# A change to a kernel

A Trainium2 kernel in raw Bass. Each change is traced through the code before it is run; then its result is given, and at the end why.

## The inputs

From the reference program:

~~~python
D_MODEL = 1024
BATCH = 1
SEQ = 512
DEPTH = 1
D_MIX = D_MODEL
D_ATTN = D_MIX // 2
N_ATTN_HEADS = 8
HEAD_DIM = D_ATTN // N_ATTN_HEADS
D_CONV = D_MIX - D_ATTN
CONV_WIDTH = 31
Q_BLOCK = 128
D_IN_PROJ = 3 * D_ATTN + N_ATTN_HEADS + 2 * D_CONV
N_KEYS = 128
N_EXPERTS = N_KEYS * N_KEYS
PEER_HEADS = 8
PEER_QUERY_DIM = 256
PEER_HALF = PEER_QUERY_DIM // 2
PEER_TOPK = 16
PEER_CHUNK = 128
D_PLE = 256
EPS = 1e-6
LN_EPS = 1e-5
kernel_name = "hymba_fox_conformer_peer_layer"
_drawn_inputs = setup_inputs
def setup_inputs(seed: int = 0) -> dict:
    key = jax.random.key(seed)
    ks = jax.random.split(key, 24)
    f32 = jnp.float32
    nrm = lambda k, shape, sc: jax.random.normal(k, shape, f32) * sc
    gain = lambda k, shape: 1.0 + 0.05 * jax.random.normal(k, shape, f32)
    L = DEPTH
    return {
        "x": nrm(ks[0], (BATCH, SEQ, D_MODEL), 1.0),
        "p": nrm(ks[1], (DEPTH, BATCH, SEQ, D_PLE), 1.0),
        "ln_mix": gain(ks[2], (L, D_MODEL)),
        "w_in": nrm(ks[3], (L, D_MODEL, D_IN_PROJ), D_MODEL ** -0.5),
        "b_fgate": 2.0 + 0.5 * jax.random.normal(ks[4], (L, N_ATTN_HEADS), f32),
        "q_norm": gain(ks[5], (L, HEAD_DIM)),
        "k_norm": gain(ks[6], (L, HEAD_DIM)),
        "conv_w": nrm(ks[7], (L, CONV_WIDTH, 1, D_CONV), CONV_WIDTH ** -0.5),
        "conv_b": nrm(ks[8], (L, D_CONV), 0.02),
        "conv_ln_g": gain(ks[9], (L, D_CONV)),
        "conv_ln_b": nrm(ks[10], (L, D_CONV), 0.02),
        "attn_out_norm": gain(ks[11], (L, D_ATTN)),
        "conv_out_norm": gain(ks[12], (L, D_CONV)),
        "w_out": nrm(ks[13], (L, D_MIX, D_MODEL), D_MIX ** -0.5),
        "ln_ffn": gain(ks[14], (L, D_MODEL)),
        "w_peer_q": nrm(ks[15], (L, D_MODEL, PEER_HEADS * PEER_QUERY_DIM), D_MODEL ** -0.5),
        "sub_keys1": nrm(ks[16], (L, N_KEYS, PEER_HALF), PEER_HALF ** -0.5),
        "sub_keys2": nrm(ks[17], (L, N_KEYS, PEER_HALF), PEER_HALF ** -0.5),
        "expert_u": nrm(ks[18], (L, N_EXPERTS, D_MODEL), D_MODEL ** -0.5),
        "expert_v": nrm(ks[19], (L, N_EXPERTS, D_MODEL), PEER_HEADS ** -0.5),
        "ln_pl": gain(ks[20], (L, D_MODEL)),
        "w_pl_gate": nrm(ks[21], (L, D_MODEL, D_MODEL), D_MODEL ** -0.5),
        "w_pl_proj": nrm(ks[22], (L, D_PLE, D_MODEL), D_PLE ** -0.5),
    }
def setup_inputs(seed=0):
    import zlib
    import numpy as np
    out = dict(_drawn_inputs(seed))
    spreads = {}
    factors = {'conv_ln_b': 3.472, 'ln_pl': 8.0}
    for name, (base, spread) in spreads.items():
        noise = np.random.default_rng([zlib.crc32(name.encode()), seed]).standard_normal(out[name].shape)
        drawn = base * np.exp(spread * noise) if base else spread * noise
        out[name] = __import__('jax').numpy.asarray(drawn.astype(out[name].dtype))
    for name, factor in factors.items():
        out[name] = (out[name] * factor).astype(out[name].dtype)
    return out
~~~

## The kernel

This version passes the check below. Parts that the changes do not touch are left out, as marked.

~~~python
from contextlib import ExitStack
import concourse.bass as bass
from concourse import mybir
from concourse.alu_op_type import AluOpType as ALU
F32, F32R, BF16, U32 = mybir.dt.float32, mybir.dt.float32r, mybir.dt.bfloat16, mybir.dt.uint32
ACT = mybir.ActivationFunctionType
AX = mybir.AxisListType
P = 128
D = 1024
S = 512
TT = S // P
KC = D // P
DA = 512
CC = DA // P
H = 8
DH = DA // H
CW = 31
PH = 8
TOP = 16
NK = 128
PLE = 256
EPS, LN_EPS = 1e-6, 1e-5
NEG = -1e38
PROJ = 0
GLU = PROJ + PLE // P
FG = GLU + 2 * CC
QK = FG + 1
VV = QK + 2 * CC
WO = VV + CC
PQ = WO + KC
EU = PQ + 2 * PH
EV = EU + NK
GA = EV + NK
END = GA + KC
RING = 4
LEAD = 3
STEP = 16
CLEAD = 2
CHUNK = 32
GT = 4
GW = GT * CHUNK
UT = 4
UNITS = P // UT
UCHUNK = CHUNK // UT
URING = 4
C_LNMIX, C_LNFFN, C_LNPL, C_YG = 0, KC, 2 * KC, 3 * KC
C_QN = 4 * KC
C_KN = C_QN + 1
C_BF = C_KN + 1
C_CB = C_BF + 1
C_CW = C_CB + CC
C_END = C_CW + CC * CW
N_CONSTS = 26
def slot(s):
    return s % RING
def hybrid_layer(nc, x, pT, stream, cols, rows, keysT, out, act_dram, gate_dram):
    ctx = ExitStack()
    with ctx:
        def sb(name, shape, dt=F32):
            return ctx.enter_context(nc.sbuf_tensor(name, shape, dt))
        def sem(name):
            return ctx.enter_context(nc.semaphore(name))
        xs = sb("xs", [P, TT, D])
# ... lines 64 to 67 left out
        ahi = sb("ahi", [P, KC, S], F32R)
        alo = sb("alo", [P, KC, S], F32R)
        colc = sb("colc", [P, C_END])
        ident = sb("ident", [P, P])
        iota = sb("iota", [P, P])
        epsc = sb("epsc", [P, 2])
        qgain = sb("qgain", [P, 1])
        ss = sb("ss", [P, 4, TT, 2])
        ms = sb("ms", [P, 4, TT, 2])
        sd = sb("sd", [P, 4, TT, 2])
        rs = sb("rs", [P, 4, TT, 2])
        diag = sb("diag", [P, TT, 2, P])
        xf = sb("xf", [P, 2, S])
        junk = sb("junk", [P, D])
        ps = ctx.enter_context(nc.psum_tensor("ps", [P, 8, S], F32))
        front = ctx.enter_context(ExitStack())
        def fb(name, shape, dt=F32):
            return front.enter_context(nc.sbuf_tensor(name, shape, dt))
# ... lines 86 to 105 left out
        with ExitStack() as only_projection:
            def ob(name, shape, dt=F32):
                return only_projection.enter_context(nc.sbuf_tensor(name, shape, dt))
# ... lines 109 to 112 left out
        with ExitStack() as before_attention:
            def ob(name, shape, dt=F32):
                return before_attention.enter_context(nc.sbuf_tensor(name, shape, dt))
# ... lines 116 to 129 left out
        def eb(name, shape, dt=F32):
            return peer.enter_context(nc.sbuf_tensor(name, shape, dt))
# ... lines 132 to 138 left out
        def rb(name, shape, dt=F32):
            return route.enter_context(nc.sbuf_tensor(name, shape, dt))
# ... lines 141 to 158 left out
        def rb(name, shape, dt=F32):
            return gates.enter_context(nc.sbuf_tensor(name, shape, dt))
# ... lines 161 to 183 left out
        qgain_done = sem("qgain_done")
        hi_done, lo_done = sem("hi_done"), sem("lo_done")
        mm_done = sem("mm_done")
        p_hi_done, p_lo_done = sem("p_hi_done"), sem("p_lo_done")
        pp_act, pp_dve = sem("pp_act"), sem("pp_dve")
        NORMS = ("x", "y", "h1", "h2")
        sq_done = {n: sem("sq_" + n) for n in NORMS}
        ms_done = {n: sem("ms_" + n) for n in NORMS}
        sd_done = {n: sem("sd_" + n) for n in NORMS}
        rs_done = {n: sem("rs_" + n) for n in NORMS}
        diag_done = {n: sem("diag_" + n) for n in NORMS}
        tr_done = {n: sem("tr_" + n) for n in NORMS}
        xf_done = {n: sem("xf_" + n) for n in NORMS}
        nhi_done = {n: sem("nhi_" + n) for n in NORMS}
        nlo_done = {n: sem("nlo_" + n) for n in NORMS}
        sig_done, glu_done, conv_done = sem("sig_done"), sem("glu_done"), sem("conv_done")
# ... lines 200 to 204 left out
        logits, max_done, exp_done, pT_tr, pT_done, o_done, rden_done, att_done = (
            sem(n) for n in ("logits", "max_done", "exp_done", "pT_tr", "pT_done", "o_done", "rden_done",
                             "att_done"))
# ... lines 208 to 210 left out
        h1_done, h2_done = sem("h1_done"), sem("h2_done")
# ... lines 212 to 225 left out
        def wait(e, sm, value, g=None, per=STEP):
            e.wait_ge(sm, value if g is None else g * per + value)
        def turn(n, g, per=STEP):
            return n if g is None else g * per + n
        def split_hi(act, s, g=None):
            if s >= END:
                return
            wait(act, w_in[slot(s)], 16 * (s // RING + 1), g, 16 * STEP // RING)
            if s >= RING:
                wait(act, mm_done, s - RING + 1, g)
            act.activation(whi[:, slot(s)], raw[:, slot(s)], ACT.Copy).then_inc(hi_done, 1)
        def split_lo(dve, s, g=None):
            if s >= END:
                return
            wait(dve, hi_done, s + 1, g)
            dve.tensor_tensor(wlo[:, slot(s)], raw[:, slot(s)], whi[:, slot(s)], ALU.subtract).then_inc(lo_done, 1)
        def u_tile(pe, s, bank, g=None):
            wait(pe, lo_done, s + 1, g)
            wh = whi[:, slot(s)].rearrange("p (k c) -> p k c", k=KC)
            wl = wlo[:, slot(s)].rearrange("p (k c) -> p k c", k=KC)
            for k in range(KC):
                pe.matmul(ps[:, bank], wl[:, k], ahi[:, k], start=(k == 0), stop=False)
                pe.matmul(ps[:, bank], wh[:, k], alo[:, k], start=False, stop=False)
                last = pe.matmul(ps[:, bank], wh[:, k], ahi[:, k], start=False, stop=(k == KC - 1))
            last.then_inc(mm_done, 1)
        def v_tile(pe, s, a_hi, a_lo, first, final, g=None):
            wait(pe, lo_done, s + 1, g)
            for t in ((1, 2, 3, 0) if s == EV and first else range(TT)):
                if s == EV and first and t == 0:
                    pe.wait_ge(u_free, 2 * PH + NK)
                tok = slice(t * P, (t + 1) * P)
                for n, (a, w) in enumerate(((a_lo, whi), (a_hi, wlo), (a_hi, whi))):
                    for half in range(2):
                        last = pe.matmul(ps[:, 2 * t + half], a[:, tok], w[:, slot(s), half * S:(half + 1) * S],
                                         start=(first and n == 0), stop=(final and n == 2))
            last.then_inc(mm_done, 1)
        def norm_src(name, t, g):
            if name == "y":
                return (att, yc)[g][:, t]
            return xs[:, t]
        def groups(name):
            return 2 if name == "y" else 1
        def width(name):
            return D // groups(name)
        def norm_act_squares(act, name, t):
            n = NORMS.index(name)
            for g in range(groups(name)):
                act.activation(junk[:, g * width(name):(g + 1) * width(name)], norm_src(name, t, g), ACT.Square,
                               accum_out=ss[:, n, t, g:g + 1]).then_inc(sq_done[name], 1)
        def norm_act_root(act, name, t):
            n, G = NORMS.index(name), groups(name)
            act.wait_ge(ms_done[name], t + 1)
            act.activation(sd[:, n, t, :G], ms[:, n, t, :G], ACT.Sqrt).then_inc(sd_done[name], 1)
        def norm_dve_mean(dve, name, t):
            n, G = NORMS.index(name), groups(name)
            dve.wait_ge(sq_done[name], G * (t + 1))
            dve.tensor_scalar(ms[:, n, t, :G], ss[:, n, t, :G], 1.0 / width(name), EPS, ALU.mult,
                              ALU.add).then_inc(ms_done[name], 1)
        def norm_dve_diag(dve, name, t):
            n, G = NORMS.index(name), groups(name)
            dve.wait_ge(sd_done[name], t + 1)
            dve.reciprocal(rs[:, n, t, :G], sd[:, n, t, :G]).then_inc(rs_done[name], 1)
            dve.wait_ge(rs_done[name], t + 1)
            for g in range(G):
                dve.tensor_scalar(diag[:, t, g], ident[:], rs[:, n, t, g:g + 1], None,
                                  ALU.mult).then_inc(diag_done[name], 1)
        def norm_pe(pe, name, t):
            G = groups(name)
            for b in range(2):
                g = b if G == 2 else 0
                pe.wait_ge(diag_done[name], G * t + g + 1)
                for c in range(4):
                    col = c if G == 2 else 4 * b + c
                    last = pe.matmul(ps[:, 2 * t + b, c * P:(c + 1) * P],
                                     norm_src(name, t, g)[:, col * P:(col + 1) * P], diag[:, t, g],
                                     start=True, stop=True)
                last.then_inc(tr_done[name], 1)
        GAIN = {"x": C_LNMIX, "y": C_YG, "h1": C_LNFFN, "h2": C_LNPL}
        def norm_dst(buf, t, b):
            return buf[:, 4 * b:4 * b + 4, t * P:(t + 1) * P]
        def norm_dve_gain(dve, name, n):
            t, b = n // 2, n % 2
            dve.wait_ge(tr_done[name], n + 1)
            if n >= 2:
                dve.wait_ge(nlo_done[name], n - 1)
            g0 = GAIN[name] + 4 * b
            dve.tensor_tensor(xf[:, n % 2].rearrange("p (c t) -> p c t", c=4),
                              ps[:, n].rearrange("p (c t) -> p c t", c=4),
                              colc[:, g0:g0 + 4].unsqueeze(2).broadcast_to([P, 4, P]),
                              ALU.mult).then_inc(xf_done[name], 1)
        def norm_act_hi(act, name, n):
            act.wait_ge(xf_done[name], n + 1)
            act.activation(norm_dst(ahi, n // 2, n % 2), xf[:, n % 2].rearrange("p (c t) -> p c t", c=4),
                           ACT.Copy).then_inc(nhi_done[name], 1)
        def norm_dve_lo(dve, name, n):
            dve.wait_ge(nhi_done[name], n + 1)
            dve.tensor_tensor(norm_dst(alo, n // 2, n % 2), xf[:, n % 2].rearrange("p (c t) -> p c t", c=4),
                              norm_dst(ahi, n // 2, n % 2), ALU.subtract).then_inc(nlo_done[name], 1)
        def norm_dve_split(dve, name):
            for n in range(2 * TT + 1):
                if n < 2 * TT:
                    norm_dve_gain(dve, name, n)
                if n >= 1:
                    norm_dve_lo(dve, name, n - 1)
        LN_AT = 20
        HEADS = [(q, h) for q in range(TT) for h in range(H)]
        def units(j):
            return [(j - 4) * 4 + i for i in range(4)] if 4 <= j < 4 + UNITS // 4 else []
        block = ctx.enter_context(nc.Block())
        @block.sync
        def _(sp):
            def load(s, g=None):
                if s >= END:
                    return
                if s >= RING:
                    wait(sp, lo_done, s - RING + 1, g)
                sp.dma_start(raw[:, slot(s)], stream[turn(s, g)]).then_inc(w_in[slot(s)], 16)
            sp.dma_start(p_raw[:], pT).then_inc(p_in, 16)
            load(0)
            load(1)
            for t in range(TT):
                sp.dma_start(xs[:, t], x[t * P:(t + 1) * P, :]).then_inc(x_in[t], 16)
            sp.dma_start(colc[:], cols).then_inc(col_in, 16)
            sp.dma_start(lnrows[:], rows).then_inc(row_in, 16)
            for s in range(2, EU):
                load(s)
                if s == WO + 3:
                    sp.wait_ge(nlo_done["y"], 2 * TT)
                    sp.dma_start(kT[:], keysT).then_inc(key_in, 16)
            with sp.Fori(0, NK // STEP) as g:
                for j in range(STEP):
                    load(EU + j, g)
            def load_group(n, g=None):
                b = n % 2
                if g is None:
                    h_src, g_src = act_dram[GT * n:GT * n + GT], gate_dram[:, :, n * GW:(n + 1) * GW]
                else:
                    h_src = act_dram[bass.ds(g * STEP + GT * n, GT)]
                    g_src = gate_dram[:, :, bass.ds(g * (STEP * CHUNK) + n * GW, GW)]
                sp.dma_start(hq[:, b], h_src.rearrange("a p t -> p a t")).then_inc(hq_in[b], 16)
                sp.dma_start(gq[:, b], g_src.rearrange("c p n -> p c n")).then_inc(gq_in[b], 16)
            for s in range(EV, EV + RING - 1):
                load(s)
# ... lines 369 to 399 left out
            def step(ins):
                ins.then_inc(consts, 1)
                n[0] += 1
                if n[0] < N_CONSTS:
                    pool.wait_ge(consts, n[0])
# ... lines 405 to 436 left out
        def _(act):
            def v_copy(n):
                act.wait_ge(v_tr, n + 1)
                act.activation(vt[:, :, n * P:(n + 1) * P], ps[:, 4 + n % 2].rearrange("p (t c) -> p t c", t=TT),
                               ACT.Copy).then_inc(vt_done, 1)
            act.wait_ge(p_in, 16)
            act.activation(p_hi[:], p_raw[:], ACT.Copy).then_inc(p_hi_done, 1)
            for s in range(2):
                split_hi(act, s)
            for t in range(TT):
                act.wait_ge(x_in[t], 16)
                if t >= 1:
                    act.wait_ge(sq_done["x"], t)
                norm_act_squares(act, "x", t)
            for t in range(TT):
                norm_act_root(act, "x", t)
            for s in range(2, RING):
                split_hi(act, s)
            act.wait_ge(mm_done, PROJ + 2)
            for b in range(4):
                act.activation(pp[:, b // 2, (b % 2) * S:(b % 2 + 1) * S], ps[:, b], ACT.Copy).then_inc(pp_act, 1)
            for s in range(RING, GLU + LEAD):
                split_hi(act, s)
            act.wait_ge(col_in, 16)
            for n in range(2 * TT):
                norm_act_hi(act, "x", n)
            act.wait_ge(consts, N_CONSTS)
            for s in range(GLU, WO):
                split_hi(act, s + LEAD)
                if s < FG:
                    if (s - GLU) % 2 == 0:
                        c = (s - GLU) // 2
                        act.wait_ge(mm_done, s + 1)
                        if c >= 2:
                            act.wait_ge(glu_done, c - 1)
                        act.activation(sig[:, c % 2], ps[:, 0], ACT.Sigmoid).then_inc(sig_done, 1)
                elif s == FG:
                    act.wait_ge(mm_done, s + 1)
                    act.activation(fz[:, 0], ps[0:H, 0], ACT.Identity,
                                   bias=colc[0:H, C_BF:C_BF + 1]).then_inc(f_act, 1)
                    act.wait_ge(f_act, 1)
                    act.activation(fz[:, 1], fz[:, 0], ACT.Abs).then_inc(f_act, 1)
# ... lines 479 to 502 left out
            for i in range(len(HEADS) + 1):
# ... lines 504 to 512 left out
                if i < len(HEADS):
# ... lines 514 to 518 left out
                    act.activation(pr[:, i % 3, :n], ps[:, 2 + i % 2, :n], ACT.Exp, bias=nmax[:, i:i + 1],
                                   accum_out=den[:, i:i + 1]).then_inc(exp_done, 1)
                if i >= 1:
                    q, h = HEADS[i - 1]
# ... lines 523 to 525 left out
                        act.wait_ge(o_done, i - 2)
                    act.activation(pT_sb[:, (i - 1) % 2, :n], ps[:, 4 + (i - 1) % 2, :n],
                                   ACT.Copy).then_inc(pT_done, 1)
            for t in range(TT):
                act.wait_ge(att_done, 2 * t + 2)
                act.wait_ge(yc_done, t + 1)
                if t >= 1:
                    act.wait_ge(sq_done["y"], 2 * t)
                norm_act_squares(act, "y", t)
            for t in range(TT):
                norm_act_root(act, "y", t)
            act.wait_ge(mm_done, WO)
            for n in range(2 * TT):
                norm_act_hi(act, "y", n)
            for s in range(WO, WO + KC):
                split_hi(act, s + LEAD)
            for t in range(TT):
                act.wait_ge(h1_done, t + 1)
                if t >= 1:
                    act.wait_ge(sq_done["h1"], t)
                norm_act_squares(act, "h1", t)
            for t in range(TT):
                norm_act_root(act, "h1", t)
            for n in range(2 * TT):
                norm_act_hi(act, "h1", n)
            for s in range(PQ, EU + 1):
                n = s - PQ
                if s < EU:
                    split_hi(act, s + LEAD)
                    act.wait_ge(mm_done, s + 1)
                    if n >= 2:
                        act.wait_ge(sc_mm, n - 1)
                    act.activation(qp[:, n % 2], ps[:, s % 2], ACT.Copy).then_inc(u_free, 1)
                if n >= 1:
                    act.wait_ge(sc_mm, n)
                    act.activation(sc[:, :, (n - 1) * NK:n * NK],
                                   ps[:, 2 + (n - 1) % 2].rearrange("p (t k) -> p t k", t=TT),
                                   ACT.Copy).then_inc(sc_done, 1)
            def gelu(n, g=None):
                wait(act, mm_done, EU + n + 1, g)
                if n >= RING:
                    wait(act, h_stored[n % RING], 16 * (n // RING), g, 16 * STEP // RING)
                act.activation(hout[:, n % RING], ps[:, (EU + n) % 2], ACT.Gelu_apprx_tanh).then_inc(u_free, 1)
                wait(act, u_free, 2 * PH + n + 1, g)
                act.dma_start(act_dram[turn(n, g)], hout[:, n % RING]).then_inc(h_stored[n % RING], 16)
            def routing_turn(it, g=None):
                if it >= 1:
                    wait(act, st_used, it, g, 1)
                act.activation(st[:], sc[:, turn(it, g, 1)].rearrange("p (h k) -> p h k", k=NK),
                               ACT.Copy).then_inc(st_done, 1)
                for j in range(STEP):
                    split_hi(act, EU + it * STEP + j + LEAD, g)
                    gelu(it * STEP + j, g)
                wait(act, vd_done, it + 1, g, 1)
                act.activation(vd[:], vd[:], ACT.Exp).then_inc(vexp_done, 1)
# ... lines 581 to 616 left out
            def coef_hi(m, g=None):
                if m >= NK:
                    return
                wait(act, cf_done, m + 1, g)
                if m >= 4:
                    wait(act, mm_done, EV + m - 3, g)
                act.activation(chi[:, m % 4], cf[:, m % 2], ACT.Copy).then_inc(chi_done, 1)
            def expert_v_turn(it, g=None):
                for j in range(STEP):
                    split_hi(act, EV + it * STEP + j + LEAD, g)
                    coef_hi(it * STEP + j + CLEAD, g)
# ... lines 628 to 632 left out
            with act.Fori(0, NK // STEP - 2) as g:
                expert_v_turn(1, g)
            expert_v_turn(NK // STEP - 1)
            for t in range(TT):
                act.wait_ge(h2_done, t + 1)
                if t >= 1:
                    act.wait_ge(sq_done["h2"], t)
                norm_act_squares(act, "h2", t)
            for t in range(TT):
                norm_act_root(act, "h2", t)
            for n in range(2 * TT):
                norm_act_hi(act, "h2", n)
            for s in range(GA, END):
                split_hi(act, s + LEAD)
            act.wait_ge(mm_done, END)
            for n in range(2 * TT):
                if n >= 2:
                    act.wait_ge(ov_done, n - 1)
                act.activation(sg[:, n % 2], ps[:, n], ACT.Sigmoid).then_inc(sg_done, 1)
        @block.vector
        def _(dve):
            dve.wait_ge(p_hi_done, 1)
            dve.tensor_tensor(p_lo[:], p_raw[:], p_hi[:], ALU.subtract).then_inc(p_lo_done, 1)
            for s in range(2):
                split_lo(dve, s)
# ... lines 658 to 662 left out
            for s in range(2, RING):
                split_lo(dve, s)
            dve.wait_ge(mm_done, PROJ + 2)
            for b in range(4, 8):
                dve.tensor_copy(pp[:, b // 2, (b % 2) * S:(b % 2 + 1) * S], ps[:, b]).then_inc(pp_dve, 1)
            for s in range(RING, GLU + LEAD):
                split_lo(dve, s)
            dve.wait_ge(col_in, 16)
            dve.tensor_scalar(qgain[:], colc[:, C_QN:C_QN + 1], DH ** -0.5, None, ALU.mult).then_inc(qgain_done, 1)
            norm_dve_split(dve, "x")
            conv = [0]
            def conv_taps(count, channels):
                for _ in range(count):
                    n = conv[0]
                    if n >= channels * CW:
                        return
                    conv[0] += 1
                    c, w = n // CW, n % CW
                    src = glu[:, c, w:w + S]
                    tap = colc[:, C_CW + c * CW + w:C_CW + c * CW + w + 1]
                    if w == 0:
                        dve.wait_ge(glu_done, c + 1)
                        dve.tensor_scalar(cy[:, c], src, tap, colc[:, C_CB + c:C_CB + c + 1], ALU.mult,
                                          ALU.add).then_inc(conv_done, 1)
                    else:
                        dve.wait_ge(conv_done, n)
                        dve.scalar_tensor_tensor(cy[:, c], src, tap, cy[:, c], ALU.mult,
                                                 ALU.add).then_inc(conv_done, 1)
# ... lines 691 to 701 left out
            def qk_norm(n):
                dve.wait_ge(qk_rms, n + 1)
                dve.wait_ge(qgain_done, 1)
                gain = colc[:, C_KN:C_KN + 1] if n % 2 else qgain[:]
                dve.scalar_tensor_tensor(qk[:, n], qk[:, n], gain, ps[:, 2 + n % 2], ALU.mult,
                                         ALU.mult).then_inc(qk_done, 1)
# ... lines 708 to 735 left out
            def heads_out(q, b):
                k, hs = 2 * q + b, slice(q * H + 4 * b, q * H + 4 * b + 4)
                dve.wait_ge(exp_done, hs.stop)
                dve.reciprocal(rden[:, hs], den[:, hs]).then_inc(rden_done, 1)
                dve.wait_ge(rden_done, k + 1)
                dve.wait_ge(o_done, hs.stop)
                dve.tensor_tensor(att[:, q, 4 * b * DH:4 * (b + 1) * DH].rearrange("p (h d) -> p h d", h=4),
                                  ps[:, 6 + b, 0:4 * DH].rearrange("p (h d) -> p h d", h=4),
                                  rden[:, hs].unsqueeze(2).broadcast_to([P, 4, DH]),
                                  ALU.mult).then_inc(att_done, 1)
            def ln_center(t):
                dve.wait_ge(cy_tr, t + 1)
                dve.bn_stats(bn[:, t], ps[:, t % 2]).then_inc(ln_stat, 1)
                dve.wait_ge(ln_stat, t + 1)
                dve.bn_aggr(mv[:, t], bn[:, t]).then_inc(ln_mean, 1)
                dve.wait_ge(ln_mean, t + 1)
                dve.tensor_scalar(yc[:, t], ps[:, t % 2], mv[:, t, 0:1], None, ALU.subtract).then_inc(ln_sub, 1)
            def ln_scale(t):
                if t == 0:
                    dve.wait_ge(lsd_done, 1)
                    dve.reciprocal(lrs[:], lsd[:]).then_inc(lrs_done, 1)
                    dve.wait_ge(lrs_done, 1)
                    dve.wait_ge(row_in, 16)
                dve.scalar_tensor_tensor(yc[:, t], yc[:, t], lrs[:, t:t + 1], lnrows[:, 0], ALU.mult,
                                         ALU.mult).then_inc(ln_gain, 1)
                dve.wait_ge(ln_gain, t + 1)
                dve.tensor_tensor(yc[:, t], yc[:, t], lnrows[:, 1], ALU.add).then_inc(ln_out, 1)
            def swish(t):
                dve.wait_ge(csg_done, t + 1)
                dve.tensor_tensor(yc[:, t], yc[:, t], csg[:, t % 2], ALU.mult).then_inc(yc_done, 1)
# ... lines 766 to 784 left out
                norm_dve_mean(dve, "y", t)
            for t in range(TT):
                norm_dve_diag(dve, "y", t)
            norm_dve_split(dve, "y")
            for s in range(WO, WO + KC):
                split_lo(dve, s + LEAD)
            dve.wait_ge(mm_done, WO + KC)
            for t in range(TT):
                dve.tensor_tensor(xs[:, t].rearrange("p (b n) -> p b n", b=2), ps[:, 2 * t:2 * t + 2],
                                  xs[:, t].rearrange("p (b n) -> p b n", b=2), ALU.add).then_inc(h1_done, 1)
            for t in range(TT):
                norm_dve_mean(dve, "h1", t)
            for t in range(TT):
                norm_dve_diag(dve, "h1", t)
            norm_dve_split(dve, "h1")
            for s in range(PQ, EU):
                split_lo(dve, s + LEAD)
            dve.wait_ge(sc_done, 2 * PH)
            def routing_turn(it, g=None):
                n = [0]
                def step(ins):
                    n[0] += 1
                    ins.then_inc(rt_a, 1)
                    return n[0]
                def need(k):
                    dve.wait_ge(rt_a, k)
# ... lines 811 to 822 left out
                def candidates(h0):
                    shape = [P, PH // 2, TOP, TOP]
                    return step(dve.tensor_tensor(
                        cand[:], v16[:, h0:h0 + 4, 0].unsqueeze(3).broadcast_to(shape),
                        v16[:, h0:h0 + 4, 1].unsqueeze(2).broadcast_to(shape), ALU.add))
# ... lines 828 to 890 left out
                def step(k, ins):
                    ins.then_inc(parts_done, 1)
                    wait(dve, parts_done, 6 * it + k, g, 6)
# ... lines 894 to 918 left out
            def gate_turn(it, g=None):
                for j in range(STEP):
                    split_lo(dve, EU + (TT + it) * STEP + j + LEAD, g)
                    if j == 3:
                        key_and_gate_parts(it, g)
                    for u in units(j + 1):
                        one_hot_rows(u, it, g)
# ... lines 926 to 928 left out
            def coef(m):
                b, e = (m // GT) % 2, m % GT
                return (hq[:, b, e].rearrange("p (c t) -> p c t", c=S // CHUNK),
                        gq[:, b, :, e * CHUNK:(e + 1) * CHUNK])
# ... lines 933 to 944 left out
            def coef_lo(m, g=None):
                if m >= NK:
                    return
                wait(dve, chi_done, m + 1, g)
                dve.tensor_tensor(clo[:, m % 4], cf[:, m % 2], chi[:, m % 4], ALU.subtract).then_inc(clo_done, 1)
            def expert_v_turn(it, g=None):
                for j in range(STEP):
                    split_lo(dve, EV + it * STEP + j + LEAD, g)
                    coef_make(it * STEP + j + CLEAD, g)
                    coef_lo(it * STEP + j + CLEAD, g)
# ... lines 955 to 960 left out
            with dve.Fori(0, NK // STEP - 2) as g:
                expert_v_turn(1, g)
            expert_v_turn(NK // STEP - 1)
            dve.wait_ge(mm_done, GA)
            for t in range(TT):
                dve.tensor_tensor(xs[:, t].rearrange("p (b n) -> p b n", b=2), ps[:, 2 * t:2 * t + 2],
                                  xs[:, t].rearrange("p (b n) -> p b n", b=2), ALU.add).then_inc(h2_done, 1)
            for t in range(TT):
                norm_dve_mean(dve, "h2", t)
            for t in range(TT):
                norm_dve_diag(dve, "h2", t)
            norm_dve_split(dve, "h2")
            for s in range(GA, END):
                split_lo(dve, s + LEAD)
            for n in range(2 * TT):
                t, half = n // 2, n % 2
                part = slice(half * S, (half + 1) * S)
                dve.wait_ge(sg_done, n + 1)
                dve.tensor_tensor(sg[:, n % 2], sg[:, n % 2], pp[:, t, part], ALU.mult).then_inc(sgp_pre, 1)
                dve.wait_ge(sgp_pre, n + 1)
                if n >= 4:
                    dve.wait_ge(out_done[n % 4], 16 * (n // 4))
                dve.tensor_tensor(ov[:, n % 4], sg[:, n % 2], xs[:, t, part], ALU.add).then_inc(ov_done, 1)
        @block.tensor
        def _(pe):
# ... lines 986 to 989 left out
            pe.wait_ge(pp_dve, 4)
            for t in range(TT):
                norm_pe(pe, "x", t)
            pe.wait_ge(nlo_done["x"], 2 * TT)
            def qk_squares(n):
                pe.wait_ge(sqk_done, n + 1)
                pe.matmul(ps[0:2 * H, 2], blk[:, n], sq[:, n % 2], start=(n == 0),
                          stop=(n == 2 * CC - 1)).then_inc(qk_sum, 1)
            def qk_spread(n):
                pe.wait_ge(r3_done, 6)
                if n == 0:
                    pe.wait_ge(rt_done, 1)
                if n >= 2:
                    pe.wait_ge(qk_done, n - 1)
                pe.matmul(ps[:, 2 + n % 2], selq[:, n], r3[:], start=True, stop=True).then_inc(qk_rms, 1)
            def v_transpose(n):
                pe.wait_ge(vT_done, n + 1)
                if n >= 2:
                    pe.wait_ge(vt_done, n - 1)
                for t in range(TT):
                    last = pe.transpose(ps[:, 4 + n % 2, t * P:(t + 1) * P], vT[:, n % 2, t * P:(t + 1) * P], ident[:])
                last.then_inc(v_tr, 1)
# ... lines 1012 to 1037 left out
            def att_logits(i):
                q, h = HEADS[i]
                n, rows_h = (q + 1) * P, slice((h % 2) * DH, (h % 2 + 1) * DH)
                bank = ps[:, 2 + i % 2]
                if i >= 2:
                    pe.wait_ge(exp_done, i - 1)
                pe.matmul(bank[:, :n], qk[rows_h, 2 * (h // 2), q * P:(q + 1) * P], qk[rows_h, 2 * (h // 2) + 1, :n],
                          start=True, stop=False)
                pe.matmul(bank[:, :n], self_[:, h], f3[:, :n], start=False, stop=False)
                pe.matmul(bank[:, n - P:n], identb[:], negmask[:], start=False, stop=True).then_inc(logits, 1)
            def att_transpose(i):
                q, h = HEADS[i]
                pe.wait_ge(exp_done, i + 1)
                if i >= 2:
                    pe.wait_ge(pT_done, i - 1)
                for k in range(q + 1):
                    last = pe.transpose(ps[:, 4 + i % 2, k * P:(k + 1) * P], pr[:, i % 3, k * P:(k + 1) * P], ident[:])
                last.then_inc(pT_tr, 1)
# ... lines 1056 to 1068 left out
            for i in range(len(HEADS) + 2):
# ... lines 1070 to 1075 left out
                if LN_AT <= i < LN_AT + TT:
# ... lines 1077 to 1080 left out
                    for c in range(CC):
                        last = pe.transpose(ps[:, t % 2, c * P:(c + 1) * P], cy[:, c, t * P:(t + 1) * P], ident[:])
                    last.then_inc(cy_tr, 1)
            pe.wait_ge(att_done, 2 * TT)
            for t in range(TT):
                norm_pe(pe, "y", t)
            pe.wait_ge(nlo_done["y"], 2 * TT)
            for s in range(WO, PQ):
                v_tile(pe, s, ahi[:, s - WO], alo[:, s - WO], s == WO, s == PQ - 1)
            for t in range(TT):
                norm_pe(pe, "h1", t)
            pe.wait_ge(nlo_done["h1"], 2 * TT)
            pe.wait_ge(key_in, 16)
            for s in range(PQ, EU + 1):
                n = s - PQ
# ... lines 1096 to 1108 left out
            def expert_u(n, g=None):
                wait(pe, u_free, 2 * PH + n - 1, g)
                u_tile(pe, EU + n, (EU + n) % 2, g)
# ... lines 1112 to 1137 left out
            pe.wait_ge(g_out, UNITS * TT)
            def expert_v_turn(it, g=None):
                for j in range(STEP):
                    m = it * STEP + j
                    wait(pe, clo_done, m + 1, g)
                    v_tile(pe, EV + m, chi[:, m % 4], clo[:, m % 4], m == 0, m == NK - 1, g)
            expert_v_turn(0)
            with pe.Fori(0, NK // STEP - 2) as g:
                expert_v_turn(1, g)
            expert_v_turn(NK // STEP - 1)
            for t in range(TT):
                if t == 0:
                    pe.wait_ge(h2_done, TT)
                norm_pe(pe, "h2", t)
            pe.wait_ge(nlo_done["h2"], 2 * TT)
            for s in range(GA, END):
                v_tile(pe, s, ahi[:, s - GA], alo[:, s - GA], s == GA, s == END - 1)
def kernel(**inputs):
    import numpy as np
    import concourse.bacc as bacc
    from concourse.bass_utils import run_bass_kernel_spmd as run
    a = {k: np.asarray(v) for k, v in inputs.items()}
    depth, batch = a["ln_mix"].shape[0], a["x"].shape[0]
    assert depth == 1 and batch == 1 and a["x"].shape[1:] == (S, D)
    def k_major(w):
        return w.reshape(KC, P, P).transpose(1, 0, 2).reshape(P, D)
    w_in = a["w_in"][0]
    at = 3 * DA + H
    col = lambda c0: k_major(w_in[:, c0:c0 + P])
    stream = np.zeros((END, P, D), np.float32)
    stream[PROJ:GLU] = a["w_pl_proj"][0].reshape(-1, P, D)
    for c in range(CC):
        stream[GLU + 2 * c] = col(at + DA + c * P)
        stream[GLU + 2 * c + 1] = col(at + c * P)
        stream[QK + 2 * c] = col(c * P)
        stream[QK + 2 * c + 1] = col(DA + c * P)
        stream[VV + c] = col(2 * DA + c * P)
    stream[FG].reshape(P, KC, P)[:, :, :H] = w_in[:, 3 * DA:at].reshape(KC, P, H).transpose(1, 0, 2)
    stream[WO:PQ] = a["w_out"][0].reshape(KC, P, D)
    for m in range(2 * PH):
        stream[PQ + m] = k_major(a["w_peer_q"][0][:, m * P:(m + 1) * P])
    stream[EU:EV] = a["expert_u"][0].reshape(NK, NK, KC, P).transpose(0, 3, 2, 1).reshape(NK, P, D)
    stream[EV:GA] = a["expert_v"][0].reshape(NK, NK, D)
    stream[GA:END] = a["w_pl_gate"][0].reshape(KC, P, D)
    cols = np.zeros((P, C_END), np.float32)
    for c0, n in ((C_LNMIX, "ln_mix"), (C_LNFFN, "ln_ffn"), (C_LNPL, "ln_pl")):
        cols[:, c0:c0 + KC] = a[n][0].reshape(KC, P).T
    cols[:, C_YG:C_YG + CC] = a["attn_out_norm"][0].reshape(CC, P).T
    cols[:, C_YG + CC:C_YG + KC] = a["conv_out_norm"][0].reshape(CC, P).T
    cols[:, C_QN] = np.concatenate([a["q_norm"][0]] * 2)
    cols[:, C_KN] = np.concatenate([a["k_norm"][0]] * 2)
    cols[:H, C_BF] = a["b_fgate"][0]
    cols[:, C_CB:C_CB + CC] = a["conv_b"][0].reshape(CC, P).T
    cols[:, C_CW:] = a["conv_w"][0][:, 0].reshape(CW, CC, P).transpose(2, 1, 0).reshape(P, CC * CW)
    rows = np.stack([a["conv_ln_g"][0], a["conv_ln_b"][0]])
    arrays = {
        "x_in": a["x"][0],
        "p_in": a["p"][0, 0].T.reshape(PLE // P, P, S).transpose(1, 0, 2),
        "stream_in": stream,
        "cols_in": cols,
        "rows_in": np.broadcast_to(rows, (P, 2, DA)),
        "keys_in": np.stack([a["sub_keys1"][0].T, a["sub_keys2"][0].T], 1),
    }
    arrays = {k: np.ascontiguousarray(v) for k, v in arrays.items()}
    nc = bacc.Bacc("TRN2", target_bir_lowering=False, num_devices=1)
    aps = [nc.dram_tensor(k, v.shape, F32, kind="ExternalInput").ap() for k, v in arrays.items()]
    out = nc.dram_tensor("layer_out", (S, D), F32, kind="ExternalOutput").ap()
    act_dram = nc.dram_tensor("act_dram", (NK, P, S), F32, kind="Internal").ap()
    gate_dram = nc.dram_tensor("gate_dram", (S // CHUNK, P, NK * CHUNK), F32, kind="Internal").ap()
    hybrid_layer(nc, *aps, out, act_dram, gate_dram)
    r = run(nc, [arrays], core_ids=[0])
    return np.asarray(r.results[0]["layer_out"]).reshape(1, S, D)
~~~

## The check

Each version is built for the chip and then run in the instruction-level simulator with its race detector on. The run must end, and the outputs must be finite and agree with the reference within bounds. A version can fail by a data race, a semaphore race, a deadlock, NaN or inf, wrong values, a read of memory that it has not written, or a refusal by the build. The simulator fills memory that was never written with NaN and refuses most reads of bytes that still belong to an earlier tile.

## Change 1, to the kernel above

~~~diff
--- before.py
+++ after.py
@@ -77,7 +77,7 @@
         sd = sb("sd", [P, 4, TT, 2])
         rs = sb("rs", [P, 4, TT, 2])
         diag = sb("diag", [P, TT, 2, P])
-        xf = sb("xf", [P, 2, S])
+        warm = sb("warm", [P, 1])
         junk = sb("junk", [P, D])
         ps = ctx.enter_context(nc.psum_tensor("ps", [P, 8, S], F32))
         front = ctx.enter_context(ExitStack())
@@ -184,6 +184,7 @@
         qgain_done = sem("qgain_done")
         hi_done, lo_done = sem("hi_done"), sem("lo_done")
         mm_done = sem("mm_done")
+        rows_done = sem("rows_done")
         p_hi_done, p_lo_done = sem("p_hi_done"), sem("p_lo_done")
         pp_act, pp_dve = sem("pp_act"), sem("pp_dve")
         NORMS = ("x", "y", "h1", "h2")
@@ -193,7 +194,6 @@
         rs_done = {n: sem("rs_" + n) for n in NORMS}
         diag_done = {n: sem("diag_" + n) for n in NORMS}
         tr_done = {n: sem("tr_" + n) for n in NORMS}
-        xf_done = {n: sem("xf_" + n) for n in NORMS}
         nhi_done = {n: sem("nhi_" + n) for n in NORMS}
         nlo_done = {n: sem("nlo_" + n) for n in NORMS}
         sig_done, glu_done, conv_done = sem("sig_done"), sem("glu_done"), sem("conv_done")
@@ -258,7 +258,14 @@
                     for half in range(2):
                         last = pe.matmul(ps[:, 2 * t + half], a[:, tok], w[:, slot(s), half * S:(half + 1) * S],
                                          start=(first and n == 0), stop=(final and n == 2))
+                if final and s >= WO and t < TT - 1:
+                    last.then_inc(rows_done, 1)
             last.then_inc(mm_done, 1)
+        def wait_rows(e, s, t):
+            if t < TT - 1:
+                e.wait_ge(rows_done, (TT - 1) * (PQ - 1, GA - 1, END - 1).index(s) + t + 1)
+            else:
+                e.wait_ge(mm_done, s + 1)
         def norm_src(name, t, g):
             if name == "y":
                 return (att, yc)[g][:, t]
@@ -267,18 +274,23 @@
             return 2 if name == "y" else 1
         def width(name):
             return D // groups(name)
-        def norm_act_squares(act, name, t):
+        squares = {n: 0 for n in NORMS}
+        def norm_act_squares(act, name, t, gs=None):
             n = NORMS.index(name)
-            for g in range(groups(name)):
-                act.activation(junk[:, g * width(name):(g + 1) * width(name)], norm_src(name, t, g), ACT.Square,
-                               accum_out=ss[:, n, t, g:g + 1]).then_inc(sq_done[name], 1)
+            for g in range(groups(name)) if gs is None else gs:
+                half = squares[name] % groups(name)
+                if squares[name] >= groups(name):
+                    act.wait_ge(sq_done[name], squares[name] - groups(name) + 1)
+                squares[name] += 1
+                act.activation(junk[:, half * width(name):(half + 1) * width(name)], norm_src(name, t, g),
+                               ACT.Square, accum_out=ss[:, n, t, g:g + 1]).then_inc(sq_done[name], 1)
         def norm_act_root(act, name, t):
             n, G = NORMS.index(name), groups(name)
             act.wait_ge(ms_done[name], t + 1)
             act.activation(sd[:, n, t, :G], ms[:, n, t, :G], ACT.Sqrt).then_inc(sd_done[name], 1)
         def norm_dve_mean(dve, name, t):
             n, G = NORMS.index(name), groups(name)
-            dve.wait_ge(sq_done[name], G * (t + 1))
+            dve.wait_ge(sq_done[name], G * (TT if name == "y" else t + 1))
             dve.tensor_scalar(ms[:, n, t, :G], ss[:, n, t, :G], 1.0 / width(name), EPS, ALU.mult,
                               ALU.add).then_inc(ms_done[name], 1)
         def norm_dve_diag(dve, name, t):
@@ -303,30 +315,40 @@
         GAIN = {"x": C_LNMIX, "y": C_YG, "h1": C_LNFFN, "h2": C_LNPL}
         def norm_dst(buf, t, b):
             return buf[:, 4 * b:4 * b + 4, t * P:(t + 1) * P]
-        def norm_dve_gain(dve, name, n):
-            t, b = n // 2, n % 2
-            dve.wait_ge(tr_done[name], n + 1)
-            if n >= 2:
-                dve.wait_ge(nlo_done[name], n - 1)
-            g0 = GAIN[name] + 4 * b
-            dve.tensor_tensor(xf[:, n % 2].rearrange("p (c t) -> p c t", c=4),
-                              ps[:, n].rearrange("p (c t) -> p c t", c=4),
-                              colc[:, g0:g0 + 4].unsqueeze(2).broadcast_to([P, 4, P]),
-                              ALU.mult).then_inc(xf_done[name], 1)
-        def norm_act_hi(act, name, n):
-            act.wait_ge(xf_done[name], n + 1)
-            act.activation(norm_dst(ahi, n // 2, n % 2), xf[:, n % 2].rearrange("p (c t) -> p c t", c=4),
-                           ACT.Copy).then_inc(nhi_done[name], 1)
-        def norm_dve_lo(dve, name, n):
-            dve.wait_ge(nhi_done[name], n + 1)
-            dve.tensor_tensor(norm_dst(alo, n // 2, n % 2), xf[:, n % 2].rearrange("p (c t) -> p c t", c=4),
-                              norm_dst(ahi, n // 2, n % 2), ALU.subtract).then_inc(nlo_done[name], 1)
-        def norm_dve_split(dve, name):
-            for n in range(2 * TT + 1):
-                if n < 2 * TT:
-                    norm_dve_gain(dve, name, n)
-                if n >= 1:
-                    norm_dve_lo(dve, name, n - 1)
+        def norm_act_hi(act, name, t):
+            for k in range(KC):
+                if k % 4 == 0:
+                    act.wait_ge(tr_done[name], 2 * t + k // 4 + 1)
+                act.activation(ahi[:, k, t * P:(t + 1) * P], ps[:, 2 * t + k // 4, k % 4 * P:(k % 4 + 1) * P],
+                               ACT.Copy, scale=colc[:, GAIN[name] + k:GAIN[name] + k + 1]).then_inc(nhi_done[name], 1)
+        def norm_dve_lo(dve, name, t):
+            for k in range(KC):
+                dve.wait_ge(nhi_done[name], KC * t + k + 1)
+                last = dve.scalar_tensor_tensor(
+                    alo[:, k, t * P:(t + 1) * P], ps[:, 2 * t + k // 4, k % 4 * P:(k % 4 + 1) * P],
+                    colc[:, GAIN[name] + k:GAIN[name] + k + 1], ahi[:, k, t * P:(t + 1) * P], ALU.mult, ALU.subtract)
+            last.then_inc(nlo_done[name], 1)
+        def norm_act(act, name, ready):
+            act.activation(warm[:], epsc[:, 0:1], ACT.Sqrt)
+            for i in range(TT + 2):
+                if 1 <= i <= TT:
+                    norm_act_root(act, name, i - 1)
+                if i < TT:
+                    act.wait_ge(ready, i + 1)
+                    norm_act_squares(act, name, i)
+                if i >= 2:
+                    norm_act_hi(act, name, i - 2)
+        def norm_dve(dve, name, s, ready):
+            for i in range(TT + 2):
+                if i < TT:
+                    wait_rows(dve, s, i)
+                    dve.tensor_tensor(xs[:, i].rearrange("p (b n) -> p b n", b=2), ps[:, 2 * i:2 * i + 2],
+                                      xs[:, i].rearrange("p (b n) -> p b n", b=2), ALU.add).then_inc(ready, 1)
+                if 1 <= i <= TT:
+                    norm_dve_mean(dve, name, i - 1)
+                    norm_dve_diag(dve, name, i - 1)
+                if i >= 2:
+                    norm_dve_lo(dve, name, i - 2)
         LN_AT = 20
         HEADS = [(q, h) for q in range(TT) for h in range(H)]
         def units(j):
@@ -350,7 +372,7 @@
             for s in range(2, EU):
                 load(s)
                 if s == WO + 3:
-                    sp.wait_ge(nlo_done["y"], 2 * TT)
+                    sp.wait_ge(nlo_done["y"], TT)
                     sp.dma_start(kT[:], keysT).then_inc(key_in, 16)
             with sp.Fori(0, NK // STEP) as g:
                 for j in range(STEP):
@@ -445,8 +467,6 @@
                 split_hi(act, s)
             for t in range(TT):
                 act.wait_ge(x_in[t], 16)
-                if t >= 1:
-                    act.wait_ge(sq_done["x"], t)
                 norm_act_squares(act, "x", t)
             for t in range(TT):
                 norm_act_root(act, "x", t)
@@ -458,8 +478,8 @@
             for s in range(RING, GLU + LEAD):
                 split_hi(act, s)
             act.wait_ge(col_in, 16)
-            for n in range(2 * TT):
-                norm_act_hi(act, "x", n)
+            for t in range(TT):
+                norm_act_hi(act, "x", t)
             act.wait_ge(consts, N_CONSTS)
             for s in range(GLU, WO):
                 split_hi(act, s + LEAD)
@@ -526,28 +546,24 @@
                         act.wait_ge(o_done, i - 2)
                     act.activation(pT_sb[:, (i - 1) % 2, :n], ps[:, 4 + (i - 1) % 2, :n],
                                    ACT.Copy).then_inc(pT_done, 1)
-            for t in range(TT):
-                act.wait_ge(att_done, 2 * t + 2)
+                if i == len(HEADS) - 2:
+                    act.wait_ge(att_done, 2 * (TT - 1))
+                    for t in range(TT - 1):
+                        norm_act_squares(act, "y", t, [0])
+            act.activation(warm[:], epsc[:, 0:1], ACT.Sqrt)
+            for t in range(TT):
                 act.wait_ge(yc_done, t + 1)
-                if t >= 1:
-                    act.wait_ge(sq_done["y"], 2 * t)
-                norm_act_squares(act, "y", t)
+                norm_act_squares(act, "y", t, [1])
+            act.wait_ge(att_done, 2 * TT)
+            norm_act_squares(act, "y", TT - 1, [0])
             for t in range(TT):
                 norm_act_root(act, "y", t)
             act.wait_ge(mm_done, WO)
-            for n in range(2 * TT):
-                norm_act_hi(act, "y", n)
+            for t in range(TT):
+                norm_act_hi(act, "y", t)
             for s in range(WO, WO + KC):
                 split_hi(act, s + LEAD)
-            for t in range(TT):
-                act.wait_ge(h1_done, t + 1)
-                if t >= 1:
-                    act.wait_ge(sq_done["h1"], t)
-                norm_act_squares(act, "h1", t)
-            for t in range(TT):
-                norm_act_root(act, "h1", t)
-            for n in range(2 * TT):
-                norm_act_hi(act, "h1", n)
+            norm_act(act, "h1", h1_done)
             for s in range(PQ, EU + 1):
                 n = s - PQ
                 if s < EU:
@@ -633,19 +649,12 @@
             with act.Fori(0, NK // STEP - 2) as g:
                 expert_v_turn(1, g)
             expert_v_turn(NK // STEP - 1)
-            for t in range(TT):
-                act.wait_ge(h2_done, t + 1)
-                if t >= 1:
-                    act.wait_ge(sq_done["h2"], t)
-                norm_act_squares(act, "h2", t)
-            for t in range(TT):
-                norm_act_root(act, "h2", t)
-            for n in range(2 * TT):
-                norm_act_hi(act, "h2", n)
+            norm_act(act, "h2", h2_done)
+            act.activation(warm[:], epsc[:, 0:1], ACT.Sigmoid)
             for s in range(GA, END):
                 split_hi(act, s + LEAD)
-            act.wait_ge(mm_done, END)
             for n in range(2 * TT):
+                wait_rows(act, END - 1, n // 2)
                 if n >= 2:
                     act.wait_ge(ov_done, n - 1)
                 act.activation(sg[:, n % 2], ps[:, n], ACT.Sigmoid).then_inc(sg_done, 1)
@@ -669,7 +678,8 @@
                 split_lo(dve, s)
             dve.wait_ge(col_in, 16)
             dve.tensor_scalar(qgain[:], colc[:, C_QN:C_QN + 1], DH ** -0.5, None, ALU.mult).then_inc(qgain_done, 1)
-            norm_dve_split(dve, "x")
+            for t in range(TT):
+                norm_dve_lo(dve, "x", t)
             conv = [0]
             def conv_taps(count, channels):
                 for _ in range(count):
@@ -785,18 +795,11 @@
                 norm_dve_mean(dve, "y", t)
             for t in range(TT):
                 norm_dve_diag(dve, "y", t)
-            norm_dve_split(dve, "y")
+            for t in range(TT):
+                norm_dve_lo(dve, "y", t)
             for s in range(WO, WO + KC):
                 split_lo(dve, s + LEAD)
-            dve.wait_ge(mm_done, WO + KC)
-            for t in range(TT):
-                dve.tensor_tensor(xs[:, t].rearrange("p (b n) -> p b n", b=2), ps[:, 2 * t:2 * t + 2],
-                                  xs[:, t].rearrange("p (b n) -> p b n", b=2), ALU.add).then_inc(h1_done, 1)
-            for t in range(TT):
-                norm_dve_mean(dve, "h1", t)
-            for t in range(TT):
-                norm_dve_diag(dve, "h1", t)
-            norm_dve_split(dve, "h1")
+            norm_dve(dve, "h1", PQ - 1, h1_done)
             for s in range(PQ, EU):
                 split_lo(dve, s + LEAD)
             dve.wait_ge(sc_done, 2 * PH)
@@ -961,15 +964,7 @@
             with dve.Fori(0, NK // STEP - 2) as g:
                 expert_v_turn(1, g)
             expert_v_turn(NK // STEP - 1)
-            dve.wait_ge(mm_done, GA)
-            for t in range(TT):
-                dve.tensor_tensor(xs[:, t].rearrange("p (b n) -> p b n", b=2), ps[:, 2 * t:2 * t + 2],
-                                  xs[:, t].rearrange("p (b n) -> p b n", b=2), ALU.add).then_inc(h2_done, 1)
-            for t in range(TT):
-                norm_dve_mean(dve, "h2", t)
-            for t in range(TT):
-                norm_dve_diag(dve, "h2", t)
-            norm_dve_split(dve, "h2")
+            norm_dve(dve, "h2", GA - 1, h2_done)
             for s in range(GA, END):
                 split_lo(dve, s + LEAD)
             for n in range(2 * TT):
@@ -990,7 +985,7 @@
             pe.wait_ge(pp_dve, 4)
             for t in range(TT):
                 norm_pe(pe, "x", t)
-            pe.wait_ge(nlo_done["x"], 2 * TT)
+            pe.wait_ge(nlo_done["x"], TT)
             def qk_squares(n):
                 pe.wait_ge(sqk_done, n + 1)
                 pe.matmul(ps[0:2 * H, 2], blk[:, n], sq[:, n % 2], start=(n == 0),
@@ -1084,12 +1079,12 @@
             pe.wait_ge(att_done, 2 * TT)
             for t in range(TT):
                 norm_pe(pe, "y", t)
-            pe.wait_ge(nlo_done["y"], 2 * TT)
+            pe.wait_ge(nlo_done["y"], TT)
             for s in range(WO, PQ):
                 v_tile(pe, s, ahi[:, s - WO], alo[:, s - WO], s == WO, s == PQ - 1)
             for t in range(TT):
                 norm_pe(pe, "h1", t)
-            pe.wait_ge(nlo_done["h1"], 2 * TT)
+            pe.wait_ge(nlo_done["h1"], TT)
             pe.wait_ge(key_in, 16)
             for s in range(PQ, EU + 1):
                 n = s - PQ
@@ -1146,10 +1141,8 @@
                 expert_v_turn(1, g)
             expert_v_turn(NK // STEP - 1)
             for t in range(TT):
-                if t == 0:
-                    pe.wait_ge(h2_done, TT)
                 norm_pe(pe, "h2", t)
-            pe.wait_ge(nlo_done["h2"], 2 * TT)
+            pe.wait_ge(nlo_done["h2"], TT)
             for s in range(GA, END):
                 v_tile(pe, s, ahi[:, s - GA], alo[:, s - GA], s == GA, s == END - 1)
 def kernel(**inputs):
~~~

### Trace

1. The hunks, in order.
- `xf` [P,2,S] goes and `warm` [P,1] comes; `rows_done` replaces the `xf_done` family.
- `v_tile` increments `rows_done` after t = 0..2 of a final tile with `s >= WO`; `wait_rows` is new.
- `norm_act_squares` gets `gs` and a running count over the halves of `junk`; `norm_dve_mean` waits for all eight squares for "y".
- `norm_dve_gain` goes. `norm_act_hi` writes `ahi` from PSUM with a pointer scale, and `norm_dve_lo` writes `alo` from the same PSUM columns.
- `norm_act` and `norm_dve` pipeline h1 and h2 by row tile.
- Thresholds on `nlo_done` fall from 2*TT to TT.
- The "y" squares of `att` tiles 0..2 move into the head loop at i = 30; `warm` activations are added.
- The final sigmoids use `wait_rows`; PE drops its wait on `h2_done`.

2. Space and names. `xf` was 2*512*4 = 4096 bytes per partition and `warm` is far smaller, so usage falls. `warm` is never read. Its input `epsc[:, 0:1]` is a constant whose write is left out; ACT has passed `act.wait_ge(consts, N_CONSTS)` before the first warm. Successive warm writes are separated by norm chains in which ACT waits on `ms_done`, which follows later ACT squares on a strict FIFO engine.

3. Row counts. Do the final tiles increment exactly three times each? The calls with `s >= WO` and final true are s = PQ-1, EV+127 = GA-1 and END-1. The Fori body passes m = 16..31, so final is false there. Totals are 3, 6 and 9; `wait_rows` asks for 1..3, 4..6 and 7..9. The t = 3 row uses `mm_done` at s+1. The counts agree, and the projection tiles are excluded by `s >= WO`.

4. Row reads against matmuls. DVE's add of row 0 reads banks 0,1 while PE writes banks 2..7. For t = 2 it reads 4,5 while PE may write 6,7. `norm_pe` t then overwrites banks 2t,2t+1 only after `pe.wait_ge(diag_done[name], ...)`, which DVE raises after that row's add. That also covers the dropped `h2_done` wait, and `xs[:, t]` is complete by then. The final sigmoid of n = 0 reads bank 0 behind `rows_done` 7, with later rows in other banks.

5. Does the h1 pipeline deadlock? Trip 0: DVE adds row 0 and ACT squares it. Trip 1: DVE adds row 1 and forms mean 0; ACT takes root 0 at `ms_done` 1 and squares row 1; DVE makes diag 0 at `sd_done` 1. Trip 2: root 1, square 2, then hi 0 after PE's `tr_done` 1 and 2; DVE makes diag 1, then lo 0 at `nhi_done` 1..8. Trip 4: root 3 and hi 2 against diag 3 and lo 2. Trip 5: hi 3 against lo 3 at 25..32. Each wait has its supplier earlier in its own queue or in another one. No cycle appears.

6. Squares of "y". The order is g0 of tiles 0,1,2, g1 of tiles 0..3, then g0 of tile 3. The halves of `junk` alternate; the third write waits for `sq_done` 1, the eighth for 6, so each half is free. `norm_dve_mean` waits for 8, which is right for the changed order. The wait `att_done` 6 at i = 30 needs query block 2, heads 16..23. The DVE loop that calls `heads_out` is left out, so its position cannot be read; the printed `heads_out` needs only exp and o counts up to 24, already passed on ACT's side.

7. `ahi`/`alo` lifetimes. For h1, PE reads of `ahi` in tiles WO..PQ-1 precede `norm_pe` in its queue, and hi 0 waits for that `norm_pe`'s `tr_done`. In `norm_dve_lo` only the eighth write increments `nlo_done`. Does that leave seven writes of `alo` unsignalled? The Trainium skill's TensorE page calls VectorE strict FIFO, so the eighth completion follows the other seven. The threshold TT then means all four row tiles.

8. Operand legality. DVE's `scalar_tensor_tensor` takes one PSUM tensor, an SBUF pointer scalar and SBUF `ahi`, so only one PSUM input is used. ACT's pointer scale is an ordinary ACTIVATE operand. Both are behind `col_in`. The value is ps*gain rounded for hi, and the remainder for lo: the same split as before.

9. Banks in the new pair. ACT does
`act.activation(ahi[:, k, ...], ps[:, 2 * t + k // 4, ...], ...).then_inc(nhi_done[name], 1)`
and DVE waits only for `nhi_done[name], KC * t + k + 1`. For "x", t = 0: ACT reads bank 0 columns 0..127 and raises the count to 1. It then goes straight on to k = 1, bank 0 columns 128..255, with no further wait because `k % 4` is 1. DVE passes its wait for 1 and reads bank 0 columns 0..127. Does anything order ACT's k = 1 with DVE's k = 0? ACT waits on `tr_done` only at k = 0 and k = 4, and that comes from PE. Nothing sends ACT a signal from DVE.

10. Both accesses are reads, with disjoint columns at that instant. Does that excuse them? The Trainium skill's PSUM page says it does not: ScalarE-read with VectorE-read in one bank and quadrant raises the collision, disjoint columns included, and readers then get wrong data. All 128 partitions are used, so every quadrant is shared. The old path had one PSUM reader here, `norm_dve_gain`, with ACT reading `xf` in SBUF. The same pair repeats for k = 1,2 and 5..7, every t, and for y, h1 and h2.

11. Across the bank edge, DVE's k = 3 reads bank 0 while ACT may be in bank 1, which is clean. That does not help k = 0..2. At t = 3, k = 4 the pair meets again in bank 7.

12. Weighing. Counts, buffer lifetimes and queue progress close on the printed lines. What stays open is the unordered ACT and DVE access to one PSUM bank, first met in the "x" norm. A detector that counts only pairs with a write would let it through, since no byte is written by either; that is the main doubt. By the stated bank rule, the forecast is a PSUM bank conflict, reported as a data race, at `norm_act_hi` against `norm_dve_lo`.

Verdict before the run: it fails with a data race (chance of passing: 45 in 100).

### Result

The version failed with a data race.

~~~text
PsumBankConflict: PSUM bank conflict (core 0): DVE READ(ps) and the earlier Activation READ(ps) both use PSUM bank 0, partitions 0-31, and nothing orders them: the earlier instruction is Activation instruction #22 and engine DVE is only synchronized with Activation instructions through #19.
Prior Instruction I-705 : ACT Activation out=[dt.float32r@ahi_set+1536:[[4096, 128], [1, 128]]] in=[dt.float32@ps_set+384:[[4096, 128], [1, 128]], 0, dt.float32@colc_set+3:[[163, 128], [1, 1]], 0] func=ActivationFunctionType.Copy  update:S[nhi_x]++1
Current Instruction I-3046 : DVE TensorScalarPtr wait:S[nhi_x]>=1 out=[dt.float32r@alo_set:[[4096, 128], [1, 128]]] in=[dt.float32@ps_set:[[4096, 128], [1, 128]], dt.float32@colc_set:[[163, 128], [1, 1]], dt.float32r@ahi_set:[[4096, 128], [1, 128]]] op0=AluOpType.mult reverse0=False op1=AluOpType.subtract reverse1=False apply_transpose=False is_tensor_scalar_addr=False is_scalar_tensor_tensor=True is_tensor_tensor_scan=False negate_second_output=False 
~~~

## Trying a fix

Steps 9 and 10 found it. Activation #22 reads `ps_set+384`, k = 3 of "x" tile 0; DVE's k = 0 read waits for `nhi_x` 1 and knows ACT through #19. The wait in `norm_dve_lo` must cover all four reads of the bank.

~~~diff
--- before.py
+++ after.py
@@ -324,5 +324,5 @@
         def norm_dve_lo(dve, name, t):
             for k in range(KC):
-                dve.wait_ge(nhi_done[name], KC * t + k + 1)
+                dve.wait_ge(nhi_done[name], KC * t + 4 * (k // 4 + 1))
                 last = dve.scalar_tensor_tensor(
                     alo[:, k, t * P:(t + 1) * P], ps[:, 2 * t + k // 4, k % 4 * P:(k % 4 + 1) * P],
~~~

DVE now waits for 4 before bank 2t and 8 before bank 2t+1, plus KC per tile, so ACT has left each bank first, in all four norms. ACT raises these counts without waiting for the same tile's lo part, so no cycle arises; the top count stays 32. Later users of the banks stand behind `nlo_done`. The remaining risk is a hidden second fault, mainly the `att_done` wait at i = 30, whose supplier's position is left out. Chance of passing: 82 in 100.

The patched version passed the check.

The run confirms the cause and the forecast, and no second fault appeared; the patched version was not run on a chip. The new thresholds cure the fault: DVE enters a bank once ACT's four reads of it are done. What goes is the overlap of the two engines inside one bank, the conflict itself; ACT may still read the next bank meanwhile. The helper serves all four norms, so the one line covers them.

## Why change 1 failed

The rule comes from the Trainium skill's PSUM page: ScalarE and VectorE in one bank and quadrant at once collide even when both only read, disjoint columns included. Before the change, VectorE alone read these columns from PSUM, and ScalarE worked from `xf` in SBUF.

A chip would be harmed whenever the reads overlap: the page measured PSUM_COLLISION and wrong data for such reads. This kernel on a chip: not run.

The trace in hindsight. The forecast was right. Steps 9 and 10 decided it, and both the place and the kind of conflict came out as forecast. One detail is false: step 10's list "k = 1,2 and 5..7". Counted by DVE's piece, the exposed ones are k = 0..2 and 4..6, because at k = 3 and k = 7 the count DVE waits for already covers ACT's last read of that bank. The forecast does not depend on it.

The doubt in step 12, that a detector might count only pairs with a write, is settled: the check refuses a read against a read. Step 2 rested on the left-out write of `epsc`, and step 6 on the left-out loop that calls `heads_out`; the patched version keeps those lines and passed, so neither stops the run in the simulator.

To carry over. When a change makes ScalarE and VectorE both read one PSUM tile, check that, in each bank and quadrant that both read, a semaphore orders every read by one engine against those by the other, not only the reads of the same piece.
